# A change to a kernel

A Trainium2 kernel in raw Bass. Each change is traced through the code before it is run; then its result is given, and at the end why.

## The inputs

From the reference program:

~~~python
D_MODEL = 1024
BATCH = 1
SEQ = 256
DEPTH = 1
N_MEM = 256
D_LRU = D_MODEL // 2
LRU_BLOCKS = 8
LRU_BLOCK_DIM = D_LRU // LRU_BLOCKS
CONV_WIDTH = 4
LRU_C = 8.0
D_ATTN = D_MODEL - D_LRU
ATTN_HEADS = 8
ATTN_HEAD_DIM = D_ATTN // ATTN_HEADS
MOBA_BLOCK = 256
MOBA_TOPK = 3
MOBA_Q_CHUNK = 16
D_IN = 2 * D_LRU + 3 * D_ATTN
CROSS_HEADS = 4
CROSS_HEAD_DIM = D_MODEL // CROSS_HEADS
PEER_KEYS = 128
PEER_EXPERTS = PEER_KEYS * PEER_KEYS
PEER_HEADS = 8
PEER_TOPK = 16
PEER_QDIM = 256
PEER_HALF = PEER_QDIM // 2
PEER_TOKEN_CHUNK = 128
PEER_V_SCALE = 0.5
EPS = 1e-6
NEG = -1e30
kernel_name = "hymba_rglru_moba_peer_block"
_drawn_inputs = setup_inputs
def setup_inputs(seed: int = 0) -> dict:
    key = jax.random.key(seed)
    ks = jax.random.split(key, 32)
    def normal(k, shape, scale):
        return jax.random.normal(k, shape, jnp.float32) * scale
    def gain(k, shape):
        return 1.0 + normal(k, shape, 0.02)
    L = DEPTH
    u_a = jax.random.uniform(ks[8], (L, D_LRU), jnp.float32, minval=0.9, maxval=0.999)
    p_a = u_a ** (1.0 / LRU_C)
    lru_lambda = jnp.log(p_a) - jnp.log1p(-p_a)
    return {
        "x": normal(ks[0], (BATCH, SEQ, D_MODEL), 1.0),
        "mem": normal(ks[1], (BATCH, N_MEM, D_MODEL), 1.0),
        "ln_mix_g": gain(ks[2], (L, D_MODEL)),
        "w_in": normal(ks[3], (L, D_MODEL, D_IN), D_MODEL ** -0.5),
        "conv_w": normal(ks[4], (L, CONV_WIDTH, D_LRU), CONV_WIDTH ** -0.5),
        "conv_b": normal(ks[5], (L, D_LRU), 0.01),
        "lru_wa": normal(ks[6], (L, LRU_BLOCKS, LRU_BLOCK_DIM, LRU_BLOCK_DIM), LRU_BLOCK_DIM ** -0.5),
        "lru_ba": normal(ks[7], (L, D_LRU), 0.01),
        "lru_wx": normal(ks[9], (L, LRU_BLOCKS, LRU_BLOCK_DIM, LRU_BLOCK_DIM), LRU_BLOCK_DIM ** -0.5),
        "lru_bx": normal(ks[10], (L, D_LRU), 0.01),
        "lru_lambda": lru_lambda,
        "gn_lru_g": gain(ks[11], (L, D_LRU)),
        "gn_attn_g": gain(ks[12], (L, D_ATTN)),
        "w_out": normal(ks[13], (L, D_MODEL, D_MODEL), D_MODEL ** -0.5),
        "ln_cross_g": gain(ks[14], (L, D_MODEL)),
        "ln_mem_g": gain(ks[15], (L, D_MODEL)),
        "w_cq": normal(ks[16], (L, D_MODEL, D_MODEL), D_MODEL ** -0.5),
        "w_ck": normal(ks[17], (L, D_MODEL, D_MODEL), D_MODEL ** -0.5),
        "w_cv": normal(ks[18], (L, D_MODEL, D_MODEL), D_MODEL ** -0.5),
        "w_co": normal(ks[19], (L, D_MODEL, D_MODEL), D_MODEL ** -0.5),
        "ln_ffn_g": gain(ks[20], (L, D_MODEL)),
        "peer_wq": normal(ks[21], (L, D_MODEL, PEER_HEADS * PEER_QDIM), D_MODEL ** -0.5),
        "peer_subkeys": normal(ks[22], (L, PEER_HEADS, 2, PEER_KEYS, PEER_HALF), PEER_HALF ** -0.5),
        "peer_u": normal(ks[23], (L, PEER_EXPERTS, D_MODEL), D_MODEL ** -0.5),
        "peer_v": normal(ks[24], (L, PEER_EXPERTS, D_MODEL), PEER_V_SCALE),
        "ln_final_g": gain(ks[25], (D_MODEL,)),
    }
def setup_inputs(seed=0):
    import zlib
    import numpy as np
    out = dict(_drawn_inputs(seed))
    spreads = {}
    factors = {'lru_ba': 8.0,
     'lru_bx': 6.934,
     'gn_lru_g': 2.789,
     'ln_cross_g': 7.406,
     'ln_mem_g': 6.05,
     'ln_final_g': 7.841,
     'ln_ffn_g': 8.0}
    for name, (base, spread) in spreads.items():
        noise = np.random.default_rng([zlib.crc32(name.encode()), seed]).standard_normal(out[name].shape)
        drawn = base * np.exp(spread * noise) if base else spread * noise
        out[name] = __import__('jax').numpy.asarray(drawn.astype(out[name].dtype))
    for name, factor in factors.items():
        out[name] = (out[name] * factor).astype(out[name].dtype)
    return out
~~~

## The kernel

This version passes the check below. Parts that the changes do not touch are left out, as marked.

~~~python
from contextlib import ExitStack
import concourse.bass as bass
from concourse import mybir
F32 = mybir.dt.float32
F32R = mybir.dt.float32r
U32 = mybir.dt.uint32
ALU = mybir.AluOpType
ACT = mybir.ActivationFunctionType
X = mybir.AxisListType.X
ds = bass.ds
P = 128
T, D = 256, 1024
TT, DC = T // P, D // P
LC = 4
HEADS, DH = 8, 64
CHEADS, CDH = 4, 256
PH, TOPK, KEYS = 8, 16, 128
CONV = 4
EPS = 1e-6
NEG = -1e30
LOWEST = -3.0e38
WCOL = 256
PAR = {}
_at = 0
for _name, _n in (("ln_mix", DC), ("ln_mem", DC), ("ln_cross", DC), ("ln_ffn", DC), ("gn_lru", LC), ("gn_attn", LC),
                  ("conv_w", CONV * LC), ("conv_b", LC), ("ba", LC), ("bx", LC), ("lam", LC)):
    PAR[_name] = (_at, _n)
    _at += _n
NPAR = _at
UNITS = ([("w_in", WCOL * i, "cols") for i in range(8)] + [("w_in", WCOL * i, "rows") for i in range(8, 10)]
         + [("w_ck", WCOL * i, "cols") for i in range(4)] + [("w_cv", WCOL * i, "rows") for i in range(4)]
         + [("w_out", WCOL * i, "groups") for i in range(4)]
         + [("w_cq", WCOL * i, "cols") for i in range(4)] + [("w_co", WCOL * i, "rows") for i in range(4)]
         + [("w_pq", WCOL * i, "cols") for i in range(8)])
U_LRU, U_GATE, U_Q, U_K, U_V, U_CK, U_CV, U_OUT, U_CQ, U_CO, U_PQ = 0, 2, 4, 6, 8, 10, 14, 18, 22, 26, 30
NU = len(UNITS)
WRAW = 4
DVE_EVAC = set(range(U_OUT, U_CQ)) | set(range(U_CO, U_PQ))
JPB = 8
GRP = 4
def build(nc, x, mem, par, wa, wx, w, keys_t, u_t, v, g_final, out):
    ctx = ExitStack()
    with ctx:
        base = 16512
        def at(name, off, shape, dt=F32):
            return nc.alloc_sbuf_tensor_at(name, [P] + shape, dt, offset=base + off)
        def sem(name):
            return ctx.enter_context(nc.semaphore(name))
        K = 1024
        act_w = at("act_w", 0, [KEYS, T])
        xr = at("xr", 128 * K, [TT, D])
        xt = at("xt", 136 * K, [DC, 2, T], F32R)
        raw = at("raw", 152 * K, [2, 2, D])
        hl = at("hl", 168 * K, [2, 2, D], F32R)
# ... lines 55 to 86 left out
        assert base + m <= 229344
        wraw = at("wraw", 0, [WRAW, DC, WCOL])
        wsp = at("wsp", 32 * K, [2, 2, DC, WCOL], F32R)
        mr = at("mr", 64 * K, [TT, D])
        v_sb = at("v_sb", 64 * K, [TT, 512])
# ... lines 92 to 109 left out
        def flat(ap):
            return ap.rearrange("p a b -> p (a b)")
        bank = [ctx.enter_context(nc.psum_tensor(f"bank{i}", [P, 512], F32)) for i in range(4, 8)]
        acc = ctx.enter_context(nc.psum_tensor("acc", [P, 4, 512], F32))
        SS, RS = 0, 16
        ND = 32
        SP = 48
        QS = 96
        WARM = 104
        GS = 72
        s_par, s_mem, s_bd, s_keys, s_gf, s_out = (sem(n) for n in (
            "s_par", "s_mem", "s_bd", "s_keys", "s_gf", "s_out"))
        s_x = [sem(f"s_x{i}") for i in range(TT)]
        s_w0, s_w0h, s_w0l, s_warm, s_yt = (sem(n) for n in ("s_w0_first", "s_w0_first_high", "s_w0_first_low", "s_warm", "s_y_tile0"))
        s_wr = [sem(f"s_wraw{i}") for i in range(WRAW)]
        s_wh, s_wl, s_wmm, s_weva, s_wevd = (sem(n) for n in ("s_w_high", "s_w_low", "s_w_mm", "s_w_evac_act", "s_w_evac_dve"))
        s_const = sem("s_const")
        s_sq, s_var, s_std, s_t0, s_res, s_xs, s_tr, s_th, s_tl = (sem(n) for n in (
            "s_squares", "s_variance", "s_deviation", "s_tile0_mm", "s_residual", "s_scaled", "s_transposed", "s_t_high", "s_t_low"))
        s_pool, s_dve, s_act = sem("s_pool_chain"), sem("s_dve_chain"), sem("s_act_chain")
        s_spe, s_spc = sem("s_softplus_exp"), sem("s_softplus_done")
        s_cv, s_lg, s_sg, s_at, s_b2, s_sqr, s_y = (sem(n) for n in (
            "s_conv", "s_lru_gate_mm", "s_lru_sigmoid", "s_lru_a_tanh", "s_lru_1ma2", "s_lru_sqrt", "s_lru_y"))
        s_gss, s_gad, s_gmm, s_gh, s_gl = (sem(n) for n in ("s_group_squares", "s_group_adds", "s_group_sums", "s_group_high", "s_group_low"))
        s_sc, s_mx, s_ex, s_pn, s_pt, s_pe, s_pv, s_pve = (sem(n) for n in (
            "s_scores", "s_att_max", "s_att_exp", "s_att_probs", "s_att_transposed", "s_att_probs_t", "s_att_pv", "s_att_out"))
        s_cl = sem("s_cross_low")
        s_ks, s_ke, s_rt, s_ge, s_gr, s_ktr, s_kte = (sem(n) for n in (
            "s_key_scores", "s_key_rows", "s_routed", "s_gate_exp", "s_gates", "s_key_transposed", "s_key_cols"))
        s_raw = [sem(f"s_raw{i}") for i in range(2)]
        s_uh, s_ul, s_um, s_ua = (sem(n) for n in ("s_u_high", "s_u_low", "s_u_mm", "s_u_gelu"))
        s_oi, s_gi, s_dif, s_ojd, s_oja, s_sqd, s_gm, s_gw = (sem(n) for n in (
            "s_onehot_i", "s_gated_i", "s_differences", "s_onehot_j_dve", "s_onehot_j_act", "s_sq_distance", "s_route_mm", "s_route_mul"))
        s_seed = sem("s_seed")
        s_vh, s_vl, s_Wh, s_Wl, s_vm = (sem(n) for n in ("s_v_high", "s_v_low", "s_a_high", "s_a_low", "s_v_mm"))
        s_fs, s_fv, s_fd, s_fin = (sem(n) for n in ("s_fin_squares", "s_fin_var", "s_fin_dev", "s_fin"))
        def pcol(name, c, n=1):
            o = PAR[name][0] + c
            return pars[:, o:o + n]
        def rows(ap):
            return ap.rearrange("(t p) d -> p t d", p=P)
        wd = {n: a.rearrange("(c p) n -> p c n", p=P) for n, a in w.items()}
        vd = v.rearrange("(i q j) d -> q i j d", i=KEYS, j=2)
        SCB, TRB, OUB = 0, 2, 3
        def wevac(eng, u):
            if u in (U_CQ - 1, U_PQ - 1):
                eng.wait_ge(s_res, TT if u < U_CQ else 2 * TT)
            elif u in DVE_EVAC:
                eng.wait_ge(s_wevd, sum(1 for k in DVE_EVAC - {U_CQ - 1} if k <= u))
            else:
                eng.wait_ge(s_weva, sum(1 for k in range(u + 1) if k not in DVE_EVAC))
        def norm_count(n, t):
            return TT * n + t + 1 + (n > 1)
        def eslot(k, part, second):
            return (hl[:, 0], hl[:, 1], hl2, hl3v if second else hl3u)[k][:, part]
        def oh_i(slot):
            return (oh_i0, oh_i1)[slot // 2][:, slot % 2]
        def oh_j(slot):
            return (oh_j0, oh_j1)[slot // 2][:, slot % 2]
        block = ctx.enter_context(nc.Block())
        @block.sync
        def _(sp):
            for t in range(TT):
                sp.dma_start(xr[:, t], x[P * t:P * t + P, :]).then_inc(s_x[t], 16)
            sp.dma_start(pars[:], par).then_inc(s_par, 16)
            sp.dma_start(wraw[:, 0, 0:4], wd["w_in"][:, 0:4, 0:WCOL]).then_inc(s_w0, 16)
            sp.dma_start(wraw[:, 0, 4:8], wd["w_in"][:, 4:8, 0:WCOL]).then_inc(s_wr[0], 16)
            def unit(u):
                name, c0, _ = UNITS[u]
                if u >= WRAW:
                    sp.wait_ge(s_wl, u - WRAW + 1)
                sp.dma_start(wraw[:, u % WRAW], wd[name][:, :, c0:c0 + WCOL]).then_inc(s_wr[u % WRAW], 16)
            unit(1)
            sp.dma_start(mr[:], rows(mem)).then_inc(s_mem, 16)
            for u in range(2, WRAW):
                unit(u)
            sp.wait_ge(s_const, 7)
            for k, src in enumerate((wa, wx)):
                for half in range(2):
                    q = slice(64 * half, 64 * half + 64)
                    sp.dma_start(bd[q, k, :, q], src[half::2].rearrange("m d e -> d m e")).then_inc(s_bd, 16)
            for u in range(WRAW, NU):
                unit(u)
                if u == U_PQ + 4:
                    sp.dma_start(keys[:], keys_t).then_inc(s_keys, 16)
            sp.wait_ge(s_pv, 8 + 4)
            for q in range(2):
                sp.dma_start(raw[:, q], u_t[q]).then_inc(s_raw[q], 16)
            with sp.Fori(1, KEYS // 4) as it:
                for q in range(2):
                    sp.wait_ge(s_ul, it * 4 - 4 + 2 * q + 2)
                    sp.dma_start(raw[:, q], u_t[ds(it * 2 + q, 1)].rearrange("o p j d -> (o p) j d")).then_inc(s_raw[q], 16)
            for q in range(2):
                sp.wait_ge(s_ul, KEYS - 4 + 2 * q + 2)
                sp.dma_start(raw[:, q], vd[q]).then_inc(s_raw[q], 16)
            sp.wait_ge(s_um, KEYS)
            sp.dma_start(gfin[:], g_final.rearrange("(o d) -> o d", o=1).broadcast_to([P, D])).then_inc(s_gf, 16)
            with sp.Fori(1, KEYS // 4) as it:
                for q in range(2):
                    sp.wait_ge(s_vl, it * 4 - 4 + 2 * q + 2)
                    sp.dma_start(raw[:, q], vd[ds(it * 2 + q, 1)].rearrange("o i j d -> (o i) j d")).then_inc(s_raw[q], 16)
            for t in range(TT):
                for n in range(2):
                    sp.wait_ge(s_fin, 2 * t + n + 1)
                    sp.dma_start(out[P * t:P * t + P, 512 * n:512 * n + 512], fin[:, t, 512 * n:512 * n + 512]).then_inc(s_out, 16)
            sp.wait_ge(s_out, 2 * 16 * TT)
        @block.gpsimd
        def _(pool):
            nc.gpsimd.memset(bd[:].rearrange("p a b c -> p (a b c)"), 0.0).then_inc(s_const, 1)
            nc.gpsimd.memset(ident[:], 0.0).then_inc(s_pool, 1)
            nc.gpsimd.memset(mask[:], 0.0).then_inc(s_pool, 1)
            pool.wait_ge(s_pool, 2)
            nc.gpsimd.affine_select(out=ident[:], in_=ident[:], compare_op=ALU.not_equal, fill=1.0, base=0,
                                    pattern=[[-1, P]], channel_multiplier=1).then_inc(s_const, 1)
            nc.gpsimd.affine_select(out=mask[:, 0:P], in_=mask[:, 0:P], compare_op=ALU.is_ge, fill=NEG, base=0,
                                    pattern=[[-1, P]], channel_multiplier=1).then_inc(s_const, 1)
            nc.gpsimd.affine_select(out=mask[:, P:3 * P], in_=mask[:, P:3 * P], compare_op=ALU.is_ge, fill=NEG, base=P,
                                    pattern=[[-1, 2 * P]], channel_multiplier=1).then_inc(s_const, 1)
            nc.gpsimd.iota(iota[:], pattern=[[1, P]], base=0, channel_multiplier=0,
                           allow_small_or_imprecise_dtypes=True).then_inc(s_const, 1)
            nc.gpsimd.memset(ones[:], 1.0).then_inc(s_const, 1)
            nc.gpsimd.memset(cx[:, :, 0:CONV - 1], 0.0).then_inc(s_const, 1)
            def add(dst, src):
                return nc.gpsimd.tensor_tensor(dst, dst, src, ALU.add)
            pool.wait_ge(s_gss, 1)
            add(r_[:, 0], r_[:, 1]).then_inc(s_gad, 1)
            add(r_[:, 2], r_[:, 3]).then_inc(s_gad, 1)
            pool.wait_ge(s_gad, 2)
            add(r_[:, 0], r_[:, 2]).then_inc(s_gad, 1)
            for c in range(1, LC):
                pool.wait_ge(s_gss, 1 + c + 1)
                pool.wait_ge(s_gad, 2 + c)
                add(i_[:, 0], i_[:, c]).then_inc(s_gad, 1)
            pool.wait_ge(s_kte, 3)
            pool.wait_ge(s_um, KEYS)
            def gate_rows(g, t0, slot):
                pool.wait_ge(s_oi, g + 1)
                nc.gpsimd.tensor_tensor(oh_i(slot), oh_i(slot), kt3[:, 2, ds(t0, GRP)].unsqueeze(2).broadcast_to([P, GRP, P]),
                                        ALU.mult).then_inc(s_gi, 1)
            def differences(t0, seen=None):
                if seen is not None:
                    pool.wait_ge(s_oja, seen)
                nc.gpsimd.tensor_tensor(sqd[:, 0], kt3[:, 1, ds(t0, GRP)].unsqueeze(2).broadcast_to([P, GRP, P]),
                                        iota[:].unsqueeze(1).broadcast_to([P, GRP, P]), ALU.subtract).then_inc(s_dif, 1)
            differences(0)
            with pool.Fori(0, T // GRP // 4 - 1) as it:
                for slot in range(4):
                    gate_rows(it * 4 + slot, it * (4 * GRP) + GRP * slot, slot)
# ... lines 258 to 263 left out
        def _(act):
            chain = [0]
            def link(ins):
                chain[0] += 1
                ins.then_inc(s_act, 1)
                act.wait_ge(s_act, chain[0])
            def w_high(u):
                act.wait_ge(s_wr[u % WRAW], 16 * (u // WRAW + 1))
                if u >= 2:
                    act.wait_ge(s_wmm, u - 1)
                nc.scalar.activation(wsp[:, u % 2, 0], wraw[:, u % WRAW], ACT.Copy).then_inc(s_wh, 1)
            def unit(u):
                if u + 2 < NU:
                    w_high(u + 2)
                if u in DVE_EVAC:
                    return
                act.wait_ge(s_wmm, u + 1)
                dst = unit_dst(u)
                for k in range(2):
                    last = nc.scalar.activation(dst(k), acc[:, 2 * (u % 2) + k, 0:WCOL], ACT.Copy)
                last.then_inc(s_weva, 1)
            def warm_sqrt():
                nc.scalar.activation(stat[:, WARM + 1:WARM + 2], stat[:, WARM:WARM + 1], ACT.Sqrt)
            def tile_deviation(n, t):
                act.wait_ge(s_var, norm_count(n, t))
                nc.scalar.activation(stat[:, RS + 2 * n + t:RS + 2 * n + t + 1], stat[:, SS + 2 * n + t:SS + 2 * n + t + 1],
                                     ACT.Sqrt).then_inc(s_std, 1)
            def squares(n, t, src, junk):
                nc.scalar.activation(junk[:, t], src[:, t], ACT.Square,
                                     accum_out=stat[:, SS + 2 * n + t:SS + 2 * n + t + 1]).then_inc(s_sq, 1)
            def split0(c0, c1):
                return nc.scalar.activation(wsp[:, 0, 0, c0:c1], wraw[:, 0, c0:c1], ACT.Copy)
            def t_high(k, gain, dst, part=(0, DC)):
                for c in range(*part):
                    if c % 2 == 0:
                        act.wait_ge(s_tr, 4 * k + c // 2 + 1)
                    nc.scalar.activation(dst[:, c, 0], bank[c // 2][:, T * (c % 2):T * (c % 2) + T], ACT.Copy,
                                         scale=pcol(gain, c)).then_inc(s_th, 1)
            def unit_dst(u):
                def cols(dst, u0):
                    return lambda k: dst[:, 2 * (u - u0) + k]
                def token_rows(dst, u0):
                    return lambda k: dst[:, k, WCOL * (u - u0):WCOL * (u - u0) + WCOL]
                if u < U_GATE:
                    return lambda k: cx[:, 2 * u + k, CONV - 1:]
                for u1, f, dst, u0 in ((U_Q, cols, gel, U_GATE), (U_K, cols, qt, U_Q), (U_V, cols, ktt, U_K),
                                       (U_CK, token_rows, v_sb, U_V), (U_CV, cols, kct, U_CK), (U_OUT, token_rows, vc, U_CV),
                                       (U_CO, cols, qct, U_CQ), (NU, cols, qpt, U_PQ)):
                    if u < u1:
                        return f(dst, u0)
            act.wait_ge(s_warm, 1)
            warm_sqrt()
            for t in range(TT):
                act.wait_ge(s_x[t], 16)
                squares(0, t, xr, xs)
                tile_deviation(0, t)
            act.wait_ge(s_w0, 16)
            split0(0, 4).then_inc(s_w0h, 1)
            act.wait_ge(s_par, 16)
            t_high(0, "ln_mix", xt, (0, 4))
            act.wait_ge(s_wr[0], 16)
            split0(4, 8).then_inc(s_wh, 1)
            t_high(0, "ln_mix", xt, (4, DC))
            w_high(1)
            act.wait_ge(s_mem, 16)
            for t in range(TT):
                squares(1, t, mr, kct[:].rearrange("p (t c) n -> p t (c n)", t=TT))
                tile_deviation(1, t)
            act.wait_ge(s_const, 7)
            for u in (0, 1):
                unit(u)
            act.wait_ge(s_weva, 2)
            for mch in range(LC):
                nc.scalar.activation(cv_[:, mch], cx[:, mch, 0:T], ACT.Identity, scale=pcol("conv_w", mch),
                                     bias=pcol("conv_b", mch)).then_inc(s_cv, 1)
            t_high(1, "ln_mem", memt)
            act.wait_ge(s_spe, 1)
            nc.scalar.activation(stat[:, SP + 4:SP + 8], stat[:, SP:SP + 4], ACT.Exp, scale=-1.0).then_inc(s_spc, 1)
# ... lines 342 to 355 left out
            for u in (6, 7):
                unit(u)
            act.wait_ge(s_weva, 4)
            nc.scalar.activation(gel[:], gel[:], ACT.Gelu).then_inc(s_at, 1)
            act.wait_ge(s_b2, 1)
            nc.scalar.activation(th_[:], th_[:], ACT.Sqrt, scale=-1.0).then_inc(s_sqr, 1)
            unit(8)
            def group_high(c):
                src, gain = (a_, "gn_lru") if c < LC else (ya, "gn_attn")
                nc.scalar.activation(mixt[:, c, 0], src[:, c % LC], ACT.Copy, scale=pcol(gain, c % LC)).then_inc(s_gh, 1)
            def softmax_exp(n, scale, widths, src):
                slot = n % 2
                st = ND + 6 * slot
                act.wait_ge(s_mx, n + 1)
                o = 0
                for t, wdt in enumerate(widths):
                    last = nc.scalar.activation(pbuf[:, slot, o:o + wdt], src[:, o:o + wdt], ACT.Exp, scale=scale,
                                                bias=stat[:, st + t:st + t + 1], accum_out=stat[:, st + 2 + t:st + 3 + t])
                    o += wdt
                last.then_inc(s_ex, 1)
            def probs_t(n, cols):
                slot = n % 2
                act.wait_ge(s_pt, n + 1)
                if n >= 2:
                    act.wait_ge(s_pv, n - 1)
                nc.scalar.activation(ptr[:, slot, 0:cols], bank[TRB][:, 0:cols], ACT.Copy).then_inc(s_pe, 1)
# ... lines 382 to 396 left out
            nc.scalar.activation(stat[:, RS + 12:RS + 16], stat[:, SS + 12:SS + 16], ACT.Sqrt).then_inc(s_std, 1)
            def residual_units(u0, n):
                def quarter(t, q):
                    c = QS + 4 * t + q
                    return nc.scalar.activation(xs[:, t, WCOL * q:WCOL * q + WCOL], xr[:, t, WCOL * q:WCOL * q + WCOL],
                                                ACT.Square, accum_out=stat[:, c:c + 1])
                for q in range(3):
                    unit(u0 + q)
                    act.wait_ge(s_wevd, 3 * (n - 2) + q + 1)
                    for t in range(TT):
                        last = quarter(t, q)
                    last.then_inc(s_sq, 1)
                for t in range(TT):
                    act.wait_ge(s_res, TT * (n - 2) + t + 1)
                    quarter(t, 3).then_inc(s_sq, 1)
                    tile_deviation(n, t)
            def after_norm(u, k, gain):
                act.wait_ge(s_wr[(u + 2) % WRAW], 16 * ((u + 2) // WRAW + 1))
                act.wait_ge(s_wmm, u + 1)
                nc.scalar.activation(wsp[:, u % 2, 0, 0:4], wraw[:, (u + 2) % WRAW, 0:4], ACT.Copy)
                t_high(k, gain, xt)
                nc.scalar.activation(wsp[:, u % 2, 0, 4:8], wraw[:, (u + 2) % WRAW, 4:8], ACT.Copy).then_inc(s_wh, 1)
            residual_units(U_OUT, 2)
            after_norm(U_CQ - 1, 2, "ln_cross")
            def cross_exp(h):
                n = HEADS + h
                softmax_exp(n, CDH ** -0.5, (T, T), bank[SCB + n % 2])
            def cross_out(h):
                act.wait_ge(s_pv, HEADS + h + 1)
                nc.scalar.activation(oct_[:, 2 * h:2 * h + 2, 0], bank[OUB][:].rearrange("p (c t) -> p c t", c=2),
                                     ACT.Copy).then_inc(s_gh, 1)
            unit(U_CQ)
            unit(U_CQ + 1)
            cross_exp(0)
            unit(U_CQ + 2)
            probs_t(HEADS, 2 * T)
            cross_exp(1)
            unit(U_CQ + 3)
            cross_out(0)
            probs_t(HEADS + 1, 2 * T)
# ... lines 437 to 443 left out
            residual_units(U_CO, 3)
            after_norm(U_PQ - 1, 3, "ln_ffn")
            for u in range(U_PQ, NU):
                unit(u)
            sr = srow[:].rearrange("p (t h) a k -> p t (h a k)", t=TT)
# ... lines 449 to 451 left out
            def split_high(k, landed, free, ready, second=False):
                if landed is not None:
                    act.wait_ge(s_raw[k // 2], landed)
                if free is not None:
                    act.wait_ge(*free)
                nc.scalar.activation(eslot(k, 0, second), raw[:, k // 2, k % 2], ACT.Copy).then_inc(ready, 1)
            def gelu(j, k):
                act.wait_ge(s_um, j + 1)
                nc.scalar.activation(act_w[:, ds(j, 1)].rearrange("p o t -> p (o t)"), bank[k % 4][:, 0:T], ACT.Gelu).then_inc(s_ua, 1)
            act.wait_ge(s_pv, HEADS + CHEADS)
            for k in range(4):
                split_high(k, 16 if k % 2 == 0 else None, (s_seed, 1) if k == 2 else None, s_uh)
            base16 = 16 * (KEYS // 4)
            with act.Fori(0, KEYS // JPB - 1) as it:
                for jj in range(JPB):
# ... lines 467 to 469 left out
                    gelu(j, jj)
                    split_high(jj % 4, (it * 2 + (jj // 4 + 2)) * 16 if jj % 2 == 0 else None, (s_um, j + 1), s_uh)
            act.wait_ge(s_rt, TT * PH)
            nc.scalar.activation(krow[:, 2], krow[:, 2], ACT.Exp).then_inc(s_ge, 1)
            for jj in range(JPB):
                j = KEYS - JPB + jj
                if jj < 4:
                    split_high(jj, base16 if jj % 2 == 0 else None, (s_um, j + 1), s_uh)
                elif jj < 7:
                    split_high(jj - 4, base16 + 16 if jj % 2 == 0 else None, (s_um, j + 1), s_vh, second=True)
                gelu(j, jj)
                if 4 <= jj < 7:
                    nc.scalar.activation(kt3[:, jj - 4], bank[jj - 4][:, T:2 * T], ACT.Copy).then_inc(s_kte, 1)
            def onehots(it, n, g, t0, slot, first):
                if not first:
                    act.wait_ge(s_gm, g - 3)
                if slot == 0:
                    act.wait_ge(s_dif, it + 1)
                    last = nc.scalar.activation(sqd[:, 0], sqd[:, 0], ACT.Square)
                for k in range(GRP if slot else 0):
                    last = nc.scalar.activation(sqd[:, slot, k], iota[:], ACT.Square, scale=-1.0, bias=kt3[:, 1, ds(t0 + k, 1)])
                last.then_inc(s_sqd, 1)
                act.wait_ge(s_sqd, n + 1)
                nc.scalar.activation(oh_j(slot), sqd[:, slot], ACT.Relu, scale=-1.0, bias=ones[:, 0:1]).then_inc(s_oja, 1)
# ... lines 494 to 499 left out
            def a_high(j, slot):
                nc.scalar.activation(whl[:, slot, 0], act_w[:, ds(j, 1)].rearrange("p o t -> p (o t)"), ACT.Copy).then_inc(s_Wh, 1)
# ... lines 502 to 505 left out
            with act.Fori(0, KEYS // 4 - 1) as it:
                for k in range(4):
                    split_high(k, (it + 2) * 16 + base16 if k % 2 == 0 else None, (s_vm, it * 4 + (k + 1)), s_vh, second=True)
                    a_high(it * 4 + (k + 4), k)
            warm_sqrt()
            for t in range(TT):
                act.wait_ge(*((s_yt, 1) if t == 0 else (s_vm, KEYS)))
                nc.scalar.activation(xs[:, t].rearrange("p (a n) -> p a n", a=2), acc[:, 2 * t:2 * t + 2, :], ACT.Square,
                                     accum_out=stat[:, SS + t:SS + t + 1]).then_inc(s_fs, 1)
# ... lines 515 to 517 left out
        def _(dve):
            V = nc.vector
            chain = [0]
            def link(ins):
                chain[0] += 1
                ins.then_inc(s_dve, 1)
                dve.wait_ge(s_dve, chain[0])
            def w_low(u):
                dve.wait_ge(s_wh, u + 1)
                V.tensor_tensor(wsp[:, u % 2, 1], wraw[:, u % WRAW], wsp[:, u % 2, 0].bitcast(F32), ALU.subtract).then_inc(s_wl, 1)
            def unit(u):
                if u + 2 < NU:
                    w_low(u + 2)
            def tile_norm(n, t, src, dst):
                dve.wait_ge(s_sq, TT * n + t + 1 if n < 2 else 2 * TT + 5 * (n - 2) + 3 + t + 1)
                ss = stat[:, SS + 2 * n + t:SS + 2 * n + t + 1]
                if n >= 2:
                    link(V.tensor_reduce(ss, stat[:, QS + 4 * t:QS + 4 * t + 4], X, ALU.add))
                V.tensor_scalar(ss, ss, 1.0 / D, EPS, ALU.mult, ALU.add).then_inc(s_var, 1)
                dve.wait_ge(s_std, norm_count(n, t))
                rd = stat[:, RS + 2 * n + t:RS + 2 * n + t + 1]
                link(V.reciprocal(rd, rd))
                V.tensor_scalar(dst[:, t], src[:, t], rd, None, ALU.mult).then_inc(s_xs, 1)
            def t_low(k, gain, dst, part=(0, DC)):
                for c in range(*part):
                    dve.wait_ge(s_th, DC * k + c + 2 - c % 2)
                    V.scalar_tensor_tensor(dst[:, c, 1], bank[c // 2][:, T * (c % 2):T * (c % 2) + T], pcol(gain, c),
                                           dst[:, c, 0].bitcast(F32), ALU.mult, ALU.subtract).then_inc(s_tl, 1)
            V.memset(stat[:, WARM:WARM + 1], 1.0).then_inc(s_warm, 1)
            for t in range(TT):
                tile_norm(0, t, xr, xs)
            dve.wait_ge(s_par, 16)
            lam = pcol("lam", 0, LC)
            c4 = lambda k: stat[:, SP + 4 * k:SP + 4 * k + 4]
            V.scalar_tensor_tensor(c4(0), lam, -1.0, lam, ALU.mult, ALU.max).then_inc(s_spe, 1)
            def split0(c0, c1):
                return V.tensor_tensor(wsp[:, 0, 1, c0:c1], wraw[:, 0, c0:c1], wsp[:, 0, 0, c0:c1].bitcast(F32), ALU.subtract)
            dve.wait_ge(s_w0h, 1)
            split0(0, 4).then_inc(s_w0l, 1)
            t_low(0, "ln_mix", xt, (0, 4))
            dve.wait_ge(s_wh, 1)
            split0(4, 8).then_inc(s_wl, 1)
            t_low(0, "ln_mix", xt, (4, DC))
            w_low(1)
            for t in range(TT):
                tile_norm(1, t, mr, mr)
            unit(0)
            unit(1)
            for s in range(1, CONV):
                dve.wait_ge(s_cv, LC * s)
                for mch in range(LC):
                    V.scalar_tensor_tensor(cv_[:, mch], cx[:, mch, s:s + T], pcol("conv_w", LC * s + mch), cv_[:, mch],
                                           ALU.mult, ALU.add).then_inc(s_cv, 1)
            t_low(1, "ln_mem", memt)
            unit(2)
            unit(3)
# ... lines 574 to 601 left out
            def normalise(n, widths):
                slot = n % 2
                st = ND + 6 * slot
                dve.wait_ge(s_ex, n + 1)
                link(V.reciprocal(stat[:, st + 4:st + 6], stat[:, st + 2:st + 4]))
                o = 0
                for t, wdt in enumerate(widths):
                    last = V.tensor_scalar(pbuf[:, slot, o:o + wdt], pbuf[:, slot, o:o + wdt], stat[:, st + 4 + t:st + 5 + t],
                                           None, ALU.mult)
                    o += wdt
                last.then_inc(s_pn, 1)
            def masked_max(h):
                slot = h % 2
                dve.wait_ge(s_sc, h + 1)
                if h >= 2:
                    dve.wait_ge(s_pt, h - 1)
                link(V.scalar_tensor_tensor(pbuf[:, slot, 0:3 * P], bank[SCB + slot][:, 0:3 * P], DH ** -0.5, mask[:],
                                            ALU.mult, ALU.add))
                V.tensor_reduce(stat[:, ND + 6 * slot:ND + 6 * slot + 1], pbuf[:, slot, 0:P], X, ALU.max, negate=True)
                V.tensor_reduce(stat[:, ND + 6 * slot + 1:ND + 6 * slot + 2], pbuf[:, slot, P:3 * P], X, ALU.max,
                                negate=True).then_inc(s_mx, 1)
            def head_out(h):
                half = slice(64 * (h % 2), 64 * (h % 2) + 64)
                dve.wait_ge(s_pv, h + 1)
                V.tensor_copy(ya[half, h // 2], bank[OUB][half, 0:T]).then_inc(s_pve, 1)
            masked_max(0)
            unit(8)
            def group_low(c):
                src, gain = (a_, "gn_lru") if c < LC else (ya, "gn_attn")
                dve.wait_ge(s_gh, c + 1)
                V.scalar_tensor_tensor(mixt[:, c, 1], src[:, c % LC], pcol(gain, c % LC), mixt[:, c, 0].bitcast(F32),
                                       ALU.mult, ALU.subtract).then_inc(s_gl, 1)
            for h in range(HEADS):
                if h == 0:
# ... lines 636 to 638 left out
                    V.tensor_tensor(a_[:], r_[:], gel[:], ALU.mult).then_inc(s_y, 1)
                else:
                    if h + 1 < HEADS:
                        masked_max(h + 1)
# ... lines 643 to 658 left out
            def out_residual(u, t):
                c0 = WCOL * (u - U_OUT)
                xc = xr[:, t, c0:c0 + WCOL]
                for g in range(2):
                    last = V.scalar_tensor_tensor(xc, acc[:, 2 * (u % 2) + t, WCOL * g:WCOL * g + WCOL],
                                                  rs[:, 2 * g + t:2 * g + t + 1], xc, ALU.mult, ALU.add)
                    if g == 0:
                        link(last)
                return last
            def cross_residual(u, t):
                c0 = WCOL * (u - U_CO)
                xc = xr[:, t, c0:c0 + WCOL]
                return V.tensor_tensor(xc, acc[:, 2 * (u % 2) + t, 0:WCOL], xc, ALU.add)
            def residual_units(u0, n, residual):
                for u in range(u0, u0 + 3):
                    dve.wait_ge(s_wmm, u + 1)
                    residual(u, 0)
                    residual(u, 1).then_inc(s_wevd, 1)
                    unit(u)
                dve.wait_ge(s_t0, n - 1)
                residual(u0 + 3, 0).then_inc(s_res, 1)
                tile_norm(n, 0, xr, xs)
                dve.wait_ge(s_wmm, u0 + 4)
                residual(u0 + 3, 1).then_inc(s_res, 1)
                tile_norm(n, 1, xr, xs)
            residual_units(U_OUT, 2, out_residual)
            t_low(2, "ln_cross", xt)
            unit(U_CQ - 1)
            def cross_max(h):
                n = HEADS + h
                st = ND + 6 * (n % 2)
                dve.wait_ge(s_sc, n + 1)
                link(V.tensor_reduce(stat[:, st:st + 2], bank[SCB + n % 2][:].rearrange("p (t k) -> p t k", t=TT), X, ALU.max))
                dve.wait_ge(s_pt, n - 1)
                V.tensor_scalar(stat[:, st:st + 2], stat[:, st:st + 2], -CDH ** -0.5, None, ALU.mult).then_inc(s_mx, 1)
                normalise(n, (T, T))
            def cross_low(h):
                dve.wait_ge(s_gh, DC + h + 1)
                V.tensor_tensor(oct_[:, 2 * h:2 * h + 2, 1], bank[OUB][:].rearrange("p (c t) -> p c t", c=2),
                                oct_[:, 2 * h:2 * h + 2, 0].bitcast(F32), ALU.subtract).then_inc(s_cl, 1)
            unit(U_CQ)
            unit(U_CQ + 1)
            cross_max(0)
            unit(U_CQ + 2)
            cross_max(1)
            unit(U_CQ + 3)
            cross_low(0)
            cross_max(2)
            cross_low(1)
            cross_max(3)
            cross_low(2)
            cross_low(3)
            residual_units(U_CO, 3, cross_residual)
            t_low(3, "ln_ffn", xt)
            unit(U_PQ - 1)
            for u in range(U_PQ, NU):
                unit(u)
            def split_low(k, ready, have, second=False):
                dve.wait_ge(*have)
                V.tensor_tensor(eslot(k, 1, second), raw[:, k // 2, k % 2], eslot(k, 0, second).bitcast(F32),
                                ALU.subtract).then_inc(ready, 1)
            ROUTE_LINKS = 20
            chain0 = chain[0]
            def route_pass(it, part):
                n = [5 * part]
                def rlink(ins):
                    n[0] += 1
                    ins.then_inc(s_dve, 1)
                    dve.wait_ge(s_dve, it * ROUTE_LINKS + (chain0 + n[0]))
                def best16(src, work, k):
                    rlink(V.max(topv[:, k, 0:8], src))
                    rlink(V.match_replace(work, topv[:, k, 0:8], src, LOWEST))
                    rlink(V.max(topv[:, k, 8:16], work))
                    V.max_index(topi[:, k, 0:8], topv[:, k, 0:8], src)
                    rlink(V.max_index(topi[:, k, 8:16], topv[:, k, 8:16], work))
                if part < 2:
                    best16(srow[:, ds(it, 1), part].rearrange("p o k -> p (o k)"), rwork[:], part)
                    rlink(V.tensor_copy(topf[:, part], topi[:, part]))
                elif part == 2:
                    rlink(V.tensor_tensor(cand[:].rearrange("p (a b) -> p a b", a=TOPK),
                                          topv[:, 0].unsqueeze(2).broadcast_to([P, TOPK, TOPK]),
                                          topv[:, 1].unsqueeze(1).broadcast_to([P, TOPK, TOPK]), ALU.add))
                    best16(cand[:], candw[:], 2)
                else:
                    V.tensor_scalar(posu[:, 0], topi[:, 2], 4, None, ALU.logical_shift_right)
                    rlink(V.tensor_scalar(posu[:, 1], topi[:, 2], 15, None, ALU.bitwise_and))
# ... lines 745 to 750 left out
                    rlink(V.tensor_reduce(kr[:, 0:2, ds(it, 1)].rearrange("p a o k -> p a (o k)"), eq[:], X, ALU.add))
                    V.tensor_scalar(kr[:, 2, ds(it, 1)], topv[:, 2:3], topv[:, 2, 0:1], None, ALU.subtract).then_inc(s_rt, 1)
            for k in range(4):
                split_low(k, s_ul, (s_uh, k + 1))
            dve.wait_ge(s_ke, 8)
            parts = 0
            for j in range(KEYS - 1):
                if j < KEYS - 4:
                    split_low(j % 4, s_ul, (s_uh, j + 5))
                else:
                    split_low(j % 4, s_vl, (s_vh, j + 5 - KEYS), second=True)
                if parts < 4 * TT * PH and 5 * (j + 1) // 8 > parts:
# ... lines 763 to 773 left out
            dve.wait_ge(s_ua, KEYS)
            def equal(dst, key, t0):
                return V.tensor_tensor(dst, iota[:].unsqueeze(1).broadcast_to([P, GRP, P]),
                                       kt3[:, key, ds(t0, GRP)].unsqueeze(2).broadcast_to([P, GRP, P]), ALU.is_equal)
            def onehots(t0, slot):
                equal(oh_i(slot), 0, t0).then_inc(s_oi, 1)
                if slot == 3:
                    equal(oh_j(slot), 1, t0).then_inc(s_ojd, 1)
            def weigh(g, t0, slot):
                dve.wait_ge(s_gm, g + 1)
                aw = act_w[:, :, ds(t0, GRP)]
                V.tensor_tensor(aw, bank[slot][:].rearrange("p (t j) -> p j t", t=GRP), aw, ALU.mult).then_inc(s_gw, 1)
# ... lines 786 to 794 left out
            def a_low(j, slot):
                dve.wait_ge(s_Wh, j + 1)
                V.tensor_tensor(whl[:, slot, 1], act_w[:, ds(j, 1)].rearrange("p o t -> p (o t)"), whl[:, slot, 0].bitcast(F32),
                                ALU.subtract).then_inc(s_Wl, 1)
            for k in range(4):
                a_low(k, k)
# ... lines 801 to 815 left out
        def _(pe):
            def transposes(n, src):
                for t in range(TT):
                    pe.wait_ge(s_xs, TT * n + t + 1)
                    for c in range(DC):
                        o = T * (c % 2) + P * t
                        last = pe.transpose(bank[c // 2][:, o:o + P], src[:, t, P * c:P * c + P], ident[:])
                        if t == 1 and c % 2:
                            last.then_inc(s_tr, 1)
            def unit(u, xin, fresh=None, part=(0, DC)):
                if u == 0:
                    pe.wait_ge(s_w0l, 1)
                elif part[0] == 0:
                    pe.wait_ge(s_wl, u + 1)
                    if u >= 2:
                        wevac(pe, u - 2)
                kind = UNITS[u][2]
                wh, wl = wsp[:, u % 2, 0], wsp[:, u % 2, 1]
                for k in range(2):
                    q = slice(P * k, P * k + P)
                    groups = ((0, LC), (LC, DC)) if kind == "groups" else ((0, DC),)
                    for g, (c0, c1) in enumerate(groups):
                        dst = acc[:, 2 * (u % 2) + k, WCOL * g:WCOL * g + WCOL]
                        for c in range(max(c0, part[0]), min(c1, part[1])):
                            if u == 0 and k == 0 and c == 4:
                                pe.wait_ge(s_wl, 1)
                            if fresh and k == 0:
                                pe.wait_ge(fresh[0], fresh[1] + c + 1)
                            if kind == "cols":
                                ops = ((wh[:, c, q], xin[:, c, 0]), (wh[:, c, q], xin[:, c, 1]), (wl[:, c, q], xin[:, c, 0]))
                            else:
                                ops = ((xin[:, c, 0, q], wh[:, c]), (xin[:, c, 0, q], wl[:, c]), (xin[:, c, 1, q], wh[:, c]))
                            for n, (a, b) in enumerate(ops):
                                last = pe.matmul(dst, a, b, start=(c == c0 and n == 0), stop=(c == c1 - 1 and n == 2))
                    if k == 0 and u in (U_CQ - 1, U_PQ - 1):
                        last.then_inc(s_t0, 1)
                if part[1] == DC:
                    last.then_inc(s_wmm, 1)
            def scores(h):
                half = slice(64 * (h % 2), 64 * (h % 2) + 64)
                b = bank[SCB + h % 2]
                if h >= 2:
                    pe.wait_ge(s_mx, h - 1)
                pe.matmul(b[:, 0:P], qt[half, h // 2, 0:P], ktt[half, h // 2, 0:P], start=True, stop=True)
                pe.matmul(b[:, P:3 * P], qt[half, h // 2, P:2 * P], ktt[half, h // 2, :], start=True, stop=True).then_inc(s_sc, 1)
            def probs_t(h):
                pe.wait_ge(s_pn, h + 1)
                if h >= 1:
                    pe.wait_ge(s_pe, h)
                p = pbuf[:, h % 2]
                pe.transpose(bank[TRB][:, 0:P], p[:, 0:P], ident[:])
                pe.transpose(bank[TRB][:, P:2 * P], p[:, P:2 * P], ident[:])
                pe.transpose(bank[TRB][:, 2 * P:3 * P], p[:, 2 * P:3 * P], ident[:]).then_inc(s_pt, 1)
            def head_pv(h):
                half = slice(64 * (h % 2), 64 * (h % 2) + 64)
                pe.wait_ge(s_pe, h + 1)
                if h >= 1:
                    pe.wait_ge(s_pve, h)
                vh = slice(DH * h, DH * h + DH)
                pe.matmul(bank[OUB][half, 0:T], v_sb[:, 0, vh], ptr[:, h % 2, 0:T], start=True, stop=False)
                pe.matmul(bank[OUB][half, P:T], v_sb[:, 1, vh], ptr[:, h % 2, T:T + P], start=False, stop=True).then_inc(s_pv, 1)
            pe.wait_ge(s_const, 7)
            transposes(0, xs)
            unit(0, xt, (s_tl, 0))
            unit(1, xt)
            transposes(1, mr)
            unit(2, xt)
            unit(3, xt)
            pe.wait_ge(s_bd, 64)
            pe.wait_ge(s_cv, CONV * LC)
# ... lines 886 to 889 left out
            for u in range(4, 9):
                unit(u, xt)
            wevac(pe, U_K + 1)
            pe.wait_ge(s_sg, LC)
            scores(0)
            for h in range(HEADS):
                if h + 1 < HEADS:
                    scores(h + 1)
                if h == 0:
                    unit(U_V + 1, xt)
                else:
                    unit(9 + h, memt)
                probs_t(h)
# ... lines 903 to 914 left out
            last.then_inc(s_gmm, 1)
            for u in range(U_OUT + 1, U_CQ):
                unit(u, mixt)
            transposes(2, xs)
            def cross_scores(h):
                n = HEADS + h
                b = bank[SCB + n % 2]
                pe.wait_ge(s_ex, n - 1)
                for t in range(TT):
                    for c in range(2):
                        last = pe.matmul(b[:, T * t:T * t + T], qct[:, 2 * h + c, P * t:P * t + P], kct[:, 2 * h + c, :],
                                         start=(c == 0), stop=(c == 1))
                last.then_inc(s_sc, 1)
            def cross_probs_t(h):
                n = HEADS + h
                pe.wait_ge(s_pn, n + 1)
                pe.wait_ge(s_pe, n)
                for t in range(TT):
                    for k in range(TT):
                        last = pe.transpose(bank[TRB][:, T * k + P * t:T * k + P * t + P], pbuf[:, n % 2, T * t + P * k:T * t + P * k + P],
                                            ident[:])
                last.then_inc(s_pt, 1)
            def cross_pv(h):
                n = HEADS + h
                pe.wait_ge(s_pe, n + 1)
                if h:
                    pe.wait_ge(s_cl, h)
                for c in range(2):
                    for k in range(TT):
                        d0 = CDH * h + P * c
                        last = pe.matmul(bank[OUB][:, T * c:T * c + T], vc[:, k, d0:d0 + P], ptr[:, n % 2, T * k:T * k + T],
                                         start=(k == 0), stop=(k == TT - 1))
                last.then_inc(s_pv, 1)
            unit(U_CQ, xt, (s_tl, 2 * DC))
            unit(U_CQ + 1, xt)
            wevac(pe, U_CQ)
            cross_scores(0)
            unit(U_CQ + 2, xt)
            wevac(pe, U_CQ + 1)
            cross_scores(1)
            cross_probs_t(0)
            unit(U_CQ + 3, xt)
            cross_pv(0)
            cross_probs_t(1)
            wevac(pe, U_CQ + 3)
            cross_scores(2)
            cross_pv(1)
            cross_scores(3)
            cross_probs_t(2)
            pe.wait_ge(s_cl, 2)
            unit(U_CO, oct_, part=(0, 2))
            cross_pv(2)
            cross_probs_t(3)
# ... lines 968 to 1019 left out
            def route(it, slot, first=False):
                pe.wait_ge(s_gi, it * 4 + (slot + 1))
                if slot == 3:
                    pe.wait_ge(s_ojd, it + 1)
                else:
                    pe.wait_ge(s_oja, it * 3 + (slot + 1))
                if not first:
                    pe.wait_ge(s_gw, it * 4 + (slot - 3))
                for k in range(GRP):
                    last = pe.matmul(bank[slot][:, P * k:P * k + P], oh_i(slot)[:, k], oh_j(slot)[:, k], start=True, stop=True)
                last.then_inc(s_gm, 1)
# ... lines 1031 to 1053 left out
def kernel(**inputs):
# ... lines 1055 to 1057 left out
    def chunks(a, n):
        return np.asarray(a).reshape(-1, n, P).transpose(2, 0, 1).reshape(P, -1)
# ... lines 1060 to 1074 left out
    ap = {k: nc.dram_tensor(k, a.shape, mybir.dt.from_np(a.dtype), kind="ExternalInput").ap() for k, a in arrays.items()}
    out = nc.dram_tensor("out", (T, D), F32, kind="ExternalOutput").ap()
# ... lines 1077 to 1081 left out
~~~

## The check

Each version is built for the chip and then run in the instruction-level simulator with its race detector on. The run must end, and the outputs must be finite and agree with the reference within bounds. A version can fail by a data race, a semaphore race, a deadlock, NaN or inf, wrong values, a read of memory that it has not written, or a refusal by the build. The simulator fills memory that was never written with NaN and refuses most reads of bytes that still belong to an earlier tile.

## Change 1, to the kernel above

~~~diff
--- before.py
+++ after.py
@@ -240,6 +240,10 @@
                 pool.wait_ge(s_gss, 1 + c + 1)
                 pool.wait_ge(s_gad, 2 + c)
                 add(i_[:, 0], i_[:, c]).then_inc(s_gad, 1)
+            for u in (U_CQ, U_PQ):
+                pool.wait_ge(s_wh, u + 1)
+                nc.gpsimd.tensor_tensor(wsp[:, u % 2, 1], wraw[:, u % WRAW], wsp[:, u % 2, 0].bitcast(F32),
+                                        ALU.subtract).then_inc(s_wl, 1)
             pool.wait_ge(s_kte, 3)
             pool.wait_ge(s_um, KEYS)
             def gate_rows(g, t0, slot):
@@ -293,8 +297,8 @@
                                      accum_out=stat[:, SS + 2 * n + t:SS + 2 * n + t + 1]).then_inc(s_sq, 1)
             def split0(c0, c1):
                 return nc.scalar.activation(wsp[:, 0, 0, c0:c1], wraw[:, 0, c0:c1], ACT.Copy)
-            def t_high(k, gain, dst, part=(0, DC)):
-                for c in range(*part):
+            def t_high(k, gain, dst):
+                for c in range(DC):
                     if c % 2 == 0:
                         act.wait_ge(s_tr, 4 * k + c // 2 + 1)
                     nc.scalar.activation(dst[:, c, 0], bank[c // 2][:, T * (c % 2):T * (c % 2) + T], ACT.Copy,
@@ -319,11 +323,10 @@
                 tile_deviation(0, t)
             act.wait_ge(s_w0, 16)
             split0(0, 4).then_inc(s_w0h, 1)
-            act.wait_ge(s_par, 16)
-            t_high(0, "ln_mix", xt, (0, 4))
             act.wait_ge(s_wr[0], 16)
             split0(4, 8).then_inc(s_wh, 1)
-            t_high(0, "ln_mix", xt, (4, DC))
+            act.wait_ge(s_par, 16)
+            t_high(0, "ln_mix", xt)
             w_high(1)
             act.wait_ge(s_mem, 16)
             for t in range(TT):
@@ -538,8 +541,8 @@
                 rd = stat[:, RS + 2 * n + t:RS + 2 * n + t + 1]
                 link(V.reciprocal(rd, rd))
                 V.tensor_scalar(dst[:, t], src[:, t], rd, None, ALU.mult).then_inc(s_xs, 1)
-            def t_low(k, gain, dst, part=(0, DC)):
-                for c in range(*part):
+            def t_low(k, gain, dst):
+                for c in range(DC):
                     dve.wait_ge(s_th, DC * k + c + 2 - c % 2)
                     V.scalar_tensor_tensor(dst[:, c, 1], bank[c // 2][:, T * (c % 2):T * (c % 2) + T], pcol(gain, c),
                                            dst[:, c, 0].bitcast(F32), ALU.mult, ALU.subtract).then_inc(s_tl, 1)
@@ -554,10 +557,9 @@
                 return V.tensor_tensor(wsp[:, 0, 1, c0:c1], wraw[:, 0, c0:c1], wsp[:, 0, 0, c0:c1].bitcast(F32), ALU.subtract)
             dve.wait_ge(s_w0h, 1)
             split0(0, 4).then_inc(s_w0l, 1)
-            t_low(0, "ln_mix", xt, (0, 4))
             dve.wait_ge(s_wh, 1)
             split0(4, 8).then_inc(s_wl, 1)
-            t_low(0, "ln_mix", xt, (4, DC))
+            t_low(0, "ln_mix", xt)
             w_low(1)
             for t in range(TT):
                 tile_norm(1, t, mr, mr)
@@ -674,7 +676,8 @@
                     dve.wait_ge(s_wmm, u + 1)
                     residual(u, 0)
                     residual(u, 1).then_inc(s_wevd, 1)
-                    unit(u)
+                    if u < u0 + 2:
+                        unit(u)
                 dve.wait_ge(s_t0, n - 1)
                 residual(u0 + 3, 0).then_inc(s_res, 1)
                 tile_norm(n, 0, xr, xs)
@@ -683,6 +686,7 @@
                 tile_norm(n, 1, xr, xs)
             residual_units(U_OUT, 2, out_residual)
             t_low(2, "ln_cross", xt)
+            dve.wait_ge(s_wl, U_CQ + 1)
             unit(U_CQ - 1)
             def cross_max(h):
                 n = HEADS + h
@@ -710,6 +714,7 @@
             cross_low(3)
             residual_units(U_CO, 3, cross_residual)
             t_low(3, "ln_ffn", xt)
+            dve.wait_ge(s_wl, U_PQ + 1)
             unit(U_PQ - 1)
             for u in range(U_PQ, NU):
                 unit(u)
~~~

### Trace

1. Hunks in order.
- Pool, after the group adds: for u = U_CQ = 22 and u = U_PQ = 30, wait `s_wh >= u + 1`, subtract `wsp[:, 0, 0]` from `wraw[:, 2]` into `wsp[:, 0, 1]`, and increment `s_wl`. (22 % 4 = 2, 30 % 4 = 2.)
- ACT: `t_high` loses `part`. Its work for norm 0 moves after both halves of `split0`, and the `s_par` wait moves too. Touches `s_th`, `s_wh`, banks 0 to 3 of `bank`.
- DVE: `t_low` loses `part`. Its work for norm 0 moves after both halves of `split0`. Touches `s_tl`, `s_wl`.
- DVE `residual_units`: `unit(u)` is skipped at u0 + 2, so `w_low(22)` and `w_low(30)` leave DVE.
- DVE: new waits `s_wl >= 23` before `unit(U_CQ - 1)` and `s_wl >= 31` before `unit(U_PQ - 1)`.

2. Is each low part still produced exactly once? DVE `residual_units(18, ...)` now calls `unit(18)` and `unit(19)`, giving `w_low(20)` and `w_low(21)`. `unit(21)` gives `w_low(23)`. Pool supplies 22. For U_CO = 26: `unit(26)`, `unit(27)` give 28 and 29, Pool gives 30, `unit(29)` gives 31. The total on `s_wl` remains one per unit, so `wait_ge(s_ul...)` and the DMA thresholds keep their totals. No count is lost.

3. Is the Pool operand set legal? All three operands are SBUF, fp32, with 128 partitions and 8 x 256 elements. The destination is float32r, as in DVE's `w_low`. No PSUM is touched. The same tensors and shapes were used by the removed instruction. Nothing here calls for a refusal.

4. Reordering at norm 0. ACT: `s_w0`, `split0(0,4)`, `s_wr[0]`, `split0(4,8)` raises `s_wh` to 1, then `s_par` and `t_high` for c = 0..7, waiting `s_tr` 1, 2, 3, 4. DVE: `s_w0h`, `s_w0l`, `s_wh >= 1`, `s_wl` = 1, then `t_low` for c = 0..7, waiting `s_th >= 2` for c = 0 (0 + 0 + 2 - 0) and `s_th >= 8` for c = 7 (0 + 7 + 2 - 1). PE issues `transposes(0, xs)`, which waits on `s_xs` from `tile_norm`, earlier on DVE. Then `unit(0)` waits `s_w0l`, each `s_tl >= c + 1`, and `s_wl >= 1` at c = 4. None of the split work waits for a transposed tile, and the DMA of unit 0 needs no wait. No cycle arises. The values of `s_th` and `s_tl` run as before. This part closes.

5. Does Pool reach its new waits without holding others up? It finishes the group adds first. The printed adds need `s_gss` up to 5 and `s_gad`. They feed the group sums that come before U_OUT's residuals. After that Pool waits `s_wh >= 23`, which comes from ACT `unit(20)` inside `residual_units(U_OUT, 2)`; that `w_high(22)` needs `s_wmm >= 21` and the DMA of unit 22. DMA 22 waits `s_wl >= 19`. All of these precede Pool's increment. For u = 30, `s_wh >= 31` comes from ACT `unit(28)`, needing `s_wmm >= 29`; DMA 30 waits `s_wl >= 27`. DVE's wait for 31 follows its own 28 and 29. No cycle is found.

6. Are the data of the Pool subtraction ordered? It reads `wsp[:, 0, 0]` and `wraw[:, 2]` after `w_high(22)`, which itself waited for the DMA. It writes `wsp[:, 0, 1]`, last read by PE unit 20, and `w_high(22)` waited `s_wmm >= 21`. The earlier DVE write of that slot, `w_low(20)`, was awaited by PE unit 20. `s_wh >= 23` carries all of it. The write has a proper predecessor.

7. Is the increment of `s_wl` itself ordered? It was raised by DVE alone, in queue order. Now Pool's increment for 22 is released by `s_wh >= 23`. Its value is meant to be the 23rd. The 22nd is DVE's `w_low(21)`, so the question is whether `s_wh >= 23` implies that `w_low(21)` has completed.

8. Follow `w_high(22)` backwards.
- ACT `unit(20)` follows `wait_ge(s_wevd, 2)`. That is met by `residual(19, 1)`.
- On DVE `unit(19)`, holding `w_low(21)`, is issued after that same `residual(19, 1)`. So `s_wevd >= 2` does not cover it.
- `s_wmm >= 21` means PE unit 20 finished. PE unit 20 waited `s_wl >= 21`, which is `w_low(20)`, and `wevac(pe, 18)`, which is `s_wevd >= 1`. Neither covers `w_low(21)`.
- The DMA of unit 22 waited `s_wl >= 19`. Not covering.
- `w_high(21)` is an input of `w_low(21)`, not a successor.
No chain from `w_low(21)` to Pool's subtraction exists. Both may be in flight, on different engines, each about to add one to a semaphore at 21.

9. Who waits in the ambiguous range? PE unit 21 does `pe.wait_ge(s_wl, 22)` and then reads `wsp[:, 1, 1]`, written by `w_low(21)`. If Pool's increment arrives first, it satisfies 22 while `w_low(21)` is unfinished. SP also waits `s_wl >= 22` before it overwrites `wraw[:, 1]` with unit 25 (25 % 4 = 1), which `w_low(21)` still reads. In likely timing DVE wins: its 2048-element fp32 subtraction takes about 2.3 µs, while ACT must first run two squares and a 2048-element copy, and Pool then needs about 4.5 µs. The Trainium skill describes the engines as running in parallel and synchronised only through semaphores, so this timing is no ordering. The values will probably be right in a plain run, but a detector sees a wait that two unordered increments can meet.

10. Does the second site close? For u = 30, `s_wh >= 31` follows `s_wevd >= 5` and `s_wmm >= 29`; `w_low(29)` is issued after `residual(27, 1)`, the increment that makes `s_wevd` 5, and PE unit 28 needs only `s_wl >= 29`. The same gap appears, with PE unit 29 waiting `s_wl >= 30`.

11. What of the increments after Pool's? `dve.wait_ge(s_wl, U_CQ + 1)` demands 23, which needs both increments, before `w_low(23)`. That side is closed: Pool's increment is ordered before DVE's next. Only the preceding side is open, since Pool waits for `s_wh` and never for `s_wl >= 22`.

12. Weighing. Norm 0, totals, operands and liveness hold. The fault is the two-producer `s_wl`, first met around unit 21: DVE's increment for 21 and Pool's for 22 are unordered while PE and SP wait for 22. The possible data hazards on `wsp[:, 1, 1]` and `wraw[:, 1]` are consequences of that ambiguity, so the semaphore race is expected to be reported first. A data race is the second candidate. The forecast is a semaphore race.

Verdict before the run: it fails with a semaphore race (chance of passing: 10 in 100).

### Result

The version failed with a semaphore race.

~~~text
SemaphoreRace: Pool (I-293) increments semaphore 118:s_w_low from 22 to 23 and is not ordered after SP (I-162)'s wait for it >= 22, which can be met by DVE (I-1496) (incremented it to 22) and also by this update: on hardware the wait may pass after either.
~~~

## Trying a fix

Steps 7 to 9 found this fault: Pool's I-293, for unit 22, raises `s_w_low` from 22 to 23 unordered with DVE's I-1496, the increment to 22 for which SP's I-162 waits. Pool must first wait for `s_wl >= u`; the loop also mends step 10's unit 30.

~~~diff
--- before.py
+++ after.py
@@ -243,4 +243,5 @@
             for u in (U_CQ, U_PQ):
                 pool.wait_ge(s_wh, u + 1)
+                pool.wait_ge(s_wl, u)
                 nc.gpsimd.tensor_tensor(wsp[:, u % 2, 1], wraw[:, u % WRAW], wsp[:, u % 2, 0].bitcast(F32),
                                         ALU.subtract).then_inc(s_wl, 1)
~~~

Pool's increments to 23 and 31 now follow the increments that the waits for 22 and 30 count. DVE's waits for 23 and 31 order the other side. `w_low(21)` and `w_low(29)` need nothing from Pool's later work, so no cycle arises. A left-out line could still hide a second fault, and the second Pool site may not have run yet, but both weigh little. Chance of passing: 92 in 100.

The patched version passed the check.

The pass confirms that the added wait suffices at both Pool sites; the patched version was not run on a chip. The patch cures the fault: each Pool increment now follows the DVE increments that the earlier waits count. Since the increment rides on the subtraction, the overlap of Pool's unit 22 and 30 with `w_low(21)` and `w_low(29)` is given up. The norm 0 hunks were not tested alone.

## Why change 1 failed

For a wait for at least a count, an increment it did not count is safe when ordered after the wait, or after the increments that it counted. This is the rule for such waits; the message names the first way, and the pass bears out the second. Before the change, DVE's queue order alone supplied that order.

A chip could be harmed (not run): an early 22 lets SP overwrite `wraw[:, 1]` while `w_low(21)` reads it.

The trace in hindsight. The forecast was right. Steps 7 to 9 decided it, and they hold. One sentence of step 2 is wrong: it names `wait_ge(s_ul...)`, but `s_ul` counts the low splits of `u_t` held in `raw` (those of `v` raise `s_vl`), and no weight split raises it; the waits meant are those on `s_wl`. The result settles the open doubt of which report comes first. The second site, in step 10, was not reported by the failing run; the patched version orders it by the same line, with a wait for 30. The data hazards of step 9 go with the race, because a count of 22 can now be reached only through `w_low(21)`. The durations in step 9 are estimates and carried no ordering.

To carry over. When one instruction of a counted series moves to another engine, check for each wait on the count that every increment it does not count is ordered after the wait, or after the increments it counts. This holds for the moved increment and for those that follow it. Otherwise add a wait that gives the order, or give the new engine its own semaphore, make its consumers wait on that, and recompute every threshold that counted the moved increment.
